# A change to a kernel

A Trainium2 kernel in Tile. Each change is traced through the code before it is run; then its result is given, and at the end why.

## The reference

~~~python
import jax, jax.numpy as jnp
from jax import lax
import numpy as np
D_MODEL = 1024
BATCH = 1
SEQ = 1024
DEPTH = 1
GM_WIDTH = D_MODEL
GM_GROUPS = 8
GM_GROUP_DIM = GM_WIDTH // GM_GROUPS
GM_CHUNK = 128
SSM_D_INNER = 2 * D_MODEL
SSM_HEAD_DIM = 64
SSM_HEADS = SSM_D_INNER // SSM_HEAD_DIM
SSM_GROUPS = 8
SSM_HEADS_PER_GROUP = SSM_HEADS // SSM_GROUPS
SSM_STATE = 128
SSM_CONV = 4
SSM_CHUNK = 128
SSM_CONV_DIM = SSM_D_INNER + 2 * SSM_GROUPS * SSM_STATE
N_BRANCH = 2
SPLITS = (
    GM_WIDTH,
    2 * GM_WIDTH,
    3 * GM_WIDTH,
    3 * GM_WIDTH + SSM_D_INNER,
    3 * GM_WIDTH + SSM_D_INNER + SSM_CONV_DIM,
    3 * GM_WIDTH + SSM_D_INNER + SSM_CONV_DIM + SSM_HEADS,
    3 * GM_WIDTH + SSM_D_INNER + SSM_CONV_DIM + SSM_HEADS + D_MODEL,
)
N_IN = 3 * GM_WIDTH + SSM_D_INNER + SSM_CONV_DIM + SSM_HEADS + N_BRANCH * D_MODEL
EPS = 1e-6
kernel_name = "hybrid_gmlp_ssd_gated_merge"
def rms_norm(x, w):
    xf = x.astype(jnp.float32)
    y = xf * lax.rsqrt(jnp.mean(xf * xf, axis=-1, keepdims=True) + EPS)
    return (y * w.astype(jnp.float32)).astype(x.dtype)
def layer_norm(x, w, b):
    xf = x.astype(jnp.float32)
    mu = jnp.mean(xf, axis=-1, keepdims=True)
    var = jnp.mean(jnp.square(xf - mu), axis=-1, keepdims=True)
    y = (xf - mu) * lax.rsqrt(var + EPS)
    return (y * w.astype(jnp.float32) + b.astype(jnp.float32)).astype(x.dtype)
def spatial_gating(u, v, ln_w, ln_b, w_s, b_s):
    b, s, _ = v.shape
    v = layer_norm(v, ln_w, ln_b)
    v = v.reshape(b, s // GM_CHUNK, GM_CHUNK, GM_GROUPS, GM_GROUP_DIM)
    mask = jnp.tril(jnp.ones((GM_CHUNK, GM_CHUNK), dtype=bool))
    w = jnp.where(mask[None], w_s, jnp.zeros_like(w_s))
    mixed = jnp.einsum('gts,bnsgd->bntgd', w, v) + b_s.T[None, None, :, :, None]
    return u * mixed.reshape(b, s, GM_WIDTH)
def causal_depthwise_conv(x, w, bias):
    k, ch = w.shape
    out = lax.conv_general_dilated(
        x, w[:, None, :], window_strides=(1,), padding=[(k - 1, 0)],
        dimension_numbers=('NWC', 'WIO', 'NWC'), feature_group_count=ch)
    return out + bias
def segsum_exp(a):
    t = a.shape[-1]
    cs = jnp.cumsum(a, axis=-1)
    diff = cs[..., :, None] - cs[..., None, :]
    mask = jnp.tril(jnp.ones((t, t), dtype=bool))
    return jnp.exp(jnp.where(mask, diff, -jnp.inf))
def ssd_scan(x, dt, a, bmat, cmat):
    b, s, h, p = x.shape
    q = SSM_CHUNK
    nc = s // q
    g, r, n = SSM_GROUPS, SSM_HEADS_PER_GROUP, SSM_STATE
    xd = (x * dt[..., None]).reshape(b, nc, q, g, r, p)
    adt = jnp.moveaxis((dt * a).astype(jnp.float32).reshape(b, nc, q, g, r), 2, -1)
    a_cs = jnp.cumsum(adt, axis=-1)
    bc = bmat.reshape(b, nc, q, g, n)
    cc = cmat.reshape(b, nc, q, g, n)
    decay = segsum_exp(adt)
    cb = jnp.einsum('bclgn,bcsgn->bcgls', cc, bc)
    y_diag = jnp.einsum('bcgls,bcgrls,bcsgrp->bclgrp', cb, decay, xd)
    decay_to_end = jnp.exp(a_cs[..., -1:] - a_cs)
    chunk_states = jnp.einsum('bcsgn,bcgrs,bcsgrp->bcgrpn', bc, decay_to_end, xd).astype(jnp.float32)
    chunk_decay = jnp.exp(a_cs[..., -1])
    def step(state, inp):
        cs, cd = inp
        return state * cd[..., None, None] + cs, state
    init = jnp.zeros((b, g, r, p, n), jnp.float32)
    _, prev_states = lax.scan(step, init, (jnp.moveaxis(chunk_states, 1, 0), jnp.moveaxis(chunk_decay, 1, 0)))
    prev_states = jnp.moveaxis(prev_states, 0, 1)
    y_off = jnp.einsum('bclgn,bcgrpn,bcgrl->bclgrp', cc, prev_states, jnp.exp(a_cs))
    return (y_diag + y_off).reshape(b, s, h, p).astype(x.dtype)
def hybrid_layer(x, c, ada_w, ada_b, norm_w, w_in, gm_ln_w, gm_ln_b, gm_ws, gm_bs,
                 conv_w, conv_b, dt_bias, a_log, d_skip, ssm_norm_w, w_proj_a, w_proj_b, w_out):
    b, s, _ = x.shape
    mod = jax.nn.silu(c) @ ada_w + ada_b
    shift, scale, gate = jnp.split(mod, 3, axis=-1)
    h = rms_norm(x, norm_w) * (1 + scale[:, None, :]) + shift[:, None, :]
    proj = h @ w_in
    gm_u, gm_v, gm_z, ssm_z, xbc, dt_raw, g_a, g_b = jnp.split(proj, SPLITS, axis=-1)
    y_a = spatial_gating(jax.nn.gelu(gm_u), jax.nn.gelu(gm_v), gm_ln_w, gm_ln_b, gm_ws, gm_bs) * jax.nn.silu(gm_z)
    xbc = jax.nn.silu(causal_depthwise_conv(xbc, conv_w, conv_b))
    xs, bm, cm = jnp.split(xbc, (SSM_D_INNER, SSM_D_INNER + SSM_GROUPS * SSM_STATE), axis=-1)
    dt = jax.nn.softplus((dt_raw + dt_bias).astype(jnp.float32))
    a = -jnp.exp(a_log.astype(jnp.float32))
    xh = xs.reshape(b, s, SSM_HEADS, SSM_HEAD_DIM)
    y_b = ssd_scan(xh, dt, a, bm.reshape(b, s, SSM_GROUPS, SSM_STATE), cm.reshape(b, s, SSM_GROUPS, SSM_STATE))
    y_b = y_b + xh * d_skip[:, None]
    yz = (y_b.reshape(b, s, SSM_D_INNER) * jax.nn.silu(ssm_z)).reshape(b, s, SSM_GROUPS, SSM_D_INNER // SSM_GROUPS)
    y_b = rms_norm(yz, ssm_norm_w.reshape(SSM_GROUPS, -1)).reshape(b, s, SSM_D_INNER)
    merged = jax.nn.sigmoid(g_a) * (y_a @ w_proj_a) + jax.nn.sigmoid(g_b) * (y_b @ w_proj_b)
    return x + gate[:, None, :] * (merged @ w_out)
def setup_inputs(seed: int = 0) -> dict:
    key = jax.random.key(seed)
    ks = jax.random.split(key, 24)
    nrm = jax.random.normal
    L, D = DEPTH, D_MODEL
    dt0 = jnp.exp(jax.random.uniform(ks[10], (L, SSM_HEADS), minval=np.log(1e-3), maxval=np.log(1e-1)))
    return {
        "x": nrm(ks[0], (BATCH, SEQ, D), jnp.float32),
        "c": nrm(ks[1], (BATCH, D), jnp.float32),
        "ada_w": nrm(ks[2], (L, D, 3 * D), jnp.float32) * D ** -0.5,
        "ada_b": 0.01 * nrm(ks[3], (L, 3 * D), jnp.float32),
        "norm_w": 1.0 + 0.1 * nrm(ks[4], (L, D), jnp.float32),
        "w_in": nrm(ks[5], (L, D, N_IN), jnp.float32) * D ** -0.5,
        "gm_ln_w": 1.0 + 0.1 * nrm(ks[6], (L, GM_WIDTH), jnp.float32),
        "gm_ln_b": 0.01 * nrm(ks[7], (L, GM_WIDTH), jnp.float32),
        "gm_ws": nrm(ks[8], (L, GM_GROUPS, GM_CHUNK, GM_CHUNK), jnp.float32) * GM_CHUNK ** -0.5,
        "gm_bs": 1.0 + 0.1 * nrm(ks[9], (L, GM_GROUPS, GM_CHUNK), jnp.float32),
        "conv_w": nrm(ks[11], (L, SSM_CONV, SSM_CONV_DIM), jnp.float32) * SSM_CONV ** -0.5,
        "conv_b": 0.01 * nrm(ks[12], (L, SSM_CONV_DIM), jnp.float32),
        "dt_bias": dt0 + jnp.log(-jnp.expm1(-dt0)),
        "a_log": jnp.log(jax.random.uniform(ks[13], (L, SSM_HEADS), minval=1.0, maxval=16.0)),
        "d_skip": 1.0 + 0.1 * nrm(ks[14], (L, SSM_HEADS), jnp.float32),
        "ssm_norm_w": 1.0 + 0.1 * nrm(ks[15], (L, SSM_D_INNER), jnp.float32),
        "w_proj_a": nrm(ks[16], (L, GM_WIDTH, D), jnp.float32) * GM_WIDTH ** -0.5,
        "w_proj_b": nrm(ks[17], (L, SSM_D_INNER, D), jnp.float32) * SSM_D_INNER ** -0.5,
        "w_out": nrm(ks[18], (L, D, D), jnp.float32) * D ** -0.5,
        "final_norm_w": 1.0 + 0.1 * nrm(ks[19], (D,), jnp.float32),
    }
def reference(x, c, ada_w, ada_b, norm_w, w_in, gm_ln_w, gm_ln_b, gm_ws, gm_bs, conv_w, conv_b,
              dt_bias, a_log, d_skip, ssm_norm_w, w_proj_a, w_proj_b, w_out, final_norm_w):
    for i in range(DEPTH):
        x = hybrid_layer(x, c, ada_w[i], ada_b[i], norm_w[i], w_in[i], gm_ln_w[i], gm_ln_b[i],
                         gm_ws[i], gm_bs[i], conv_w[i], conv_b[i], dt_bias[i], a_log[i], d_skip[i],
                         ssm_norm_w[i], w_proj_a[i], w_proj_b[i], w_out[i])
    return rms_norm(x, final_norm_w)
_drawn_inputs = setup_inputs
def setup_inputs(seed=0):
    import zlib
    import numpy as np
    out = dict(_drawn_inputs(seed))
    spreads = {}
    factors = {'ada_b': 5.493,
     'gm_ln_w': 3.422,
     'gm_ln_b': 39.527,
     'conv_b': 24.003,
     'd_skip': 20.294,
     'gm_bs': 2.72}
    for name, (base, spread) in spreads.items():
        noise = np.random.default_rng([zlib.crc32(name.encode()), seed]).standard_normal(out[name].shape)
        drawn = base * np.exp(spread * noise) if base else spread * noise
        out[name] = __import__('jax').numpy.asarray(drawn.astype(out[name].dtype))
    for name, factor in factors.items():
        out[name] = (out[name] * factor).astype(out[name].dtype)
    return out
~~~

## The kernel

This version passes the check below. Parts that the changes do not touch are left out, as marked.

~~~python
from contextlib import ExitStack
import concourse.bass as bass
import concourse.tile as tile
from concourse import mybir
from concourse._compat import with_exitstack
from concourse.masks import make_identity
F32 = mybir.dt.float32
F32R = mybir.dt.float32r
I32 = mybir.dt.int32
AF = mybir.ActivationFunctionType
ALU = mybir.AluOpType
PSUM = bass.MemoryType.PSUM
DRAM = bass.MemoryType.DRAM
P = 128
D = 1024
S = 1024
KT = D // P
NCH = S // P
NG = 8
HPG = 4
NH = 32
HD = 64
EPS = 1e-6
# ... lines 24 to 26 left out
COL_DT = 9216
# ... lines 28 to 35 left out
):
    nc = tc.nc
    hand = [False]
    class Engine:
        def __init__(self, e):
            self.e = e
# ... lines 42 to 46 left out
    V, A, G, PE = Engine(nc.vector), Engine(nc.scalar), Engine(nc.gpsimd), nc.tensor
    ctx.enter_context(nc.allow_non_contiguous_dma(reason="small parameter vectors"))
    x, out = x[0], out[0]
    ada_w, w_in, gm_ws, gm_bs = ada_w[0], w_in[0], gm_ws[0], gm_bs[0]
    w_proj_a, w_proj_b, w_out = w_proj_a[0], w_proj_b[0], w_out[0]
    dram = ctx.enter_context(tc.tile_pool(name="dram", bufs=1, space=DRAM))
    def dt_(shape, name):
        return dram.tile(shape, F32, name=name, tag=name)
    acs_d = dt_([NG, 4, HPG, 256], "acs_d")
    rs_d = [dt_([1, S], f"rs_d{g}") for g in range(NG)]
    ss_d = [[dt_([1, 512], f"ss_d{g}_{q}") for q in range(2)] for g in range(NG)]
    v_d = dt_([NCH, P, D], "v_d")
    ya_d = [dt_([P, S], f"ya_d{g}") for g in range(NG)]
    mt_d = [dt_([P, S], f"mt_d{g}") for g in range(NG)]
# ... lines 61 to 67 stand in the diff
    def cst(shape, name, dt=F32):
        return const.tile(shape, dt, name=name, tag=name)
    pin = tc.keep_in_program_order
    def mm(acc, l, r, first=True, last=True):
        pin(PE.matmul(acc, l, r, start=first, stop=last))
    def tp(dst, src, idn):
        pin(PE.transpose(dst, src, idn))
    def f32(t):
        return t.bitcast(F32)
    def move(dst, src):
        pin(nc.sync.dma_start(dst, src))
    load = move
    def store(dst, src):
        A.dma_start(dst, src)
    ident = cst([P, P], "ident")
    make_identity(nc, ident)
    ones = cst([P, P], "ones")
    G.memset(ones, 1.0)
    tri = cst([P, P], "tri")
    G.affine_select(out=tri, in_=ones, compare_op=ALU.is_ge, fill=0.0, base=0,
                    pattern=[[1, P]], channel_multiplier=-1)
# ... lines 89 to 93 left out
        for _ in range(3):
# ... lines 95 to 97 left out
    par = cst([P, P], "par")
# ... lines 99 to 101 left out
    sc = cst([P, KT], "sc")
# ... lines 103 to 106 left out
    ssq = cst([P, NG * NCH], "ssq")
# ... lines 108 to 111 left out
    lnb = par2[:, 56:64]
    hpool = tc.tile_pool(name="hpool", bufs=1, reuse_waits="tile")
    hp = hpool.__enter__()
# ... lines 115 to 134 stand in the diff
    w4p = w4pool.__enter__()
    w4 = [w4p, 6]
# ... lines 137 to 146 stand in the diff
        def aw_tile(n):
            return p0.tile([P, KT, 2, P], F32, name=f"aw{n}", tag="aw", bufs=2)
        dsk = p0.tile([P, NH], F32, name="dsk", tag="dsk")
        hf2 = {}
        def hf_tile(k, h):
            if k not in hf2:
                hf2[k] = wide(f"hf{k}")
            return hf2[k][:, h * 512 : (h + 1) * 512]
        aw[0] = aw_tile(0)
        hfs[0, 0] = hf_tile(0, 0)
        pk = p0.tile([P, P], F32, name="pk", tag="pk")
        V.memset(pk, 0.0)
        scz = p0.tile([P, KT, 32], F32, name="scz", tag="scz")
        V.memset(scz, 0.0)
        pkb = p0.tile([P, 2, P], F32, name="pkb", tag="pkb")
# ... lines 162 to 168 stand in the diff
            if n:
                aw[n] = aw_tile(n)
            for j in range(2):
                load(aw[n][:, :, j, :],
# ... lines 173 to 214 stand in the diff
                q = i % 4
                mm(pm[32 * q : 32 * q + 32, 0:256], scz[:, i, :], aw[n][:, i].rearrange("p j c -> p (j c)"),
                   i < 4, i >= 4)
            row = p0.tile([P, 256], F32, name=f"row{n}", tag="row", bufs=2)
            pin(V.tensor_copy(row, pm[:, 0:256]) if n == 0 else A.copy(row, pm[:, 0:256]))
            mds[n] = row
        def modulation(n):
            k, pm, row = KS[n], pms[n], mds[n]
            for j in range(2):
                mm(pm[:, 256 + j : 257 + j], row[:, j * P : (j + 1) * P], ones[:, 0:1])
            md = p0.tile([P, 2], F32, name=f"md{n}", tag="md", bufs=3)
            pin(V.tensor_add(md[:, 0:1], pm[:, 256:257], par[:, 16 + k : 17 + k]))
# ... lines 227 to 243 stand in the diff
                hh, hl = bop[nm][0][k % 4], bop[nm][1][k % 4]
# ... lines 245 to 308 stand in the diff
            if eng is A:
# ... lines 310 to 355 stand in the diff
                pin(V.tensor_copy((par2, cwt)[i], pp[:, i * P : (i + 1) * P]))
# ... lines 357 to 384 stand in the diff
    wspool = tc.tile_pool(name="wspool", bufs=1, reuse_waits="tile")
    wsp = wspool.__enter__()
    gmpool = tc.tile_pool(name="gmpool", bufs=1, side="right", reuse_waits="tile")
    gm = gmpool.__enter__()
    gxpool = tc.tile_pool(name="gxpool", bufs=1, side="right", reuse_waits="tile")
    gx = gxpool.__enter__()
# ... lines 391 to 405 stand in the diff
        return psum.tile([P, 512], F32, name=name, tag=f"k{at_bank[name]}")
    def release(*names):
        free.extend(at_bank.pop(name) for name in names if name in at_bank)
    def numbered(pool, c):
        for b in range(8):
            pool.tile([P, 512], F32, name=f"{c}{b}_0", tag=f"{c}{b}")
# ... lines 412 to 421 left out
    def wt(name, tag, bufs, dt=F32R):
        return (wsp if tag == "ws" else wp).tile([P, 512], dt, name=name, tag=tag, bufs=bufs)
    def pair_weights(name, c1, c2, pinned=False):
        a = {}
        for nm, col, k0 in (("11", c1, 0), ("21", c2, 0), ("22", c2, 4), ("12", c1, 4)):
# ... lines 427 to 429 left out
        s1, s2, s4 = (wt(f"s{i}{name}", "ws", 8, F32) for i in (1, 2, 4))
        s3 = a["21"]
        parts = {"p1": a["11"], "p5": s1, "p6": s2, "p3": s4, "p2": a["12"], "p7": s3, "p4": a["22"]}
        ops = {}
        def parts_of(*nms):
            for nm in nms:
                if nm not in ops:
                    ops[nm] = wt(f"{nm}{name}h", "wh", 8), wt(f"{nm}{name}l", "wl", 8)
                (hi, lo), t, keep = ops[nm], parts[nm], pin if pinned else lambda i: i
                keep(A.copy(hi, t))
                keep(V.tensor_sub(lo, t, f32(hi)))
# ... lines 441 to 477 stand in the diff
        else:
            V.tensor_add(s1, s3, a["22"])
            V.tensor_sub(s2, s1, a["11"])
            V.tensor_sub(s4, a["12"], s2)
            V.tensor_sub(s3, a["11"], s3)
            parts_of("p1", "p5", "p6", "p3", "p2", "p7", "p4")
        return ops
# ... lines 485 to 496 left out
    def v_load(u):
        nm, k = VU[u]
        vraw[u] = ts = []
        for i, (c, k0) in enumerate(VA[nm]):
            if nm == "p5" and i:
                if k % 2 == 0:
                    vsum["t", k // 2] = gx.tile([P, 2, 512], F32, name=f"s1v{k}", tag="wst", bufs=2)
                t = vsum[k] = vsum["t", k // 2][:, k % 2]
            else:
# ... lines 506 to 512 stand in the diff
        if nm == "p5":
            t = ts[1]
            V.tensor_add(t, t, ts[0])
        elif nm == "p6":
            V.tensor_sub(vsum[k], vsum[k], t)
            t = vsum[k]
        elif nm == "p3":
            V.tensor_sub(t, t, vsum[k])
# ... lines 521 to 528 stand in the diff
        xs += [bank(f"vx{j}") for j in (2, 3)]
        ws = {}
        def place(q, j):
            if j == 0:
                ws[q] = [None, None]
            if j % 2 == 0:
                ws[q][j // 2] = wide(f"v{q}{j // 2}")
            return ws[q][j // 2][:, j % 2 * 512 : (j % 2 + 1) * 512]
        def at(q, j):
            return ws[q][j // 2][:, j % 2 * 512 : (j % 2 + 1) * 512]
        def leave(q, j, h, c):
            t = at(q, j)
            V.bn_stats(bst[:, 4 * h + j, c, :], t)
            if j % 2:
                ch = 4 * h + j - 1
# ... lines 544 to 577 left out
        for n, nm in enumerate(("p1", "p2", "p5", "p6", "p3", "p7", "p4")):
# ... lines 579 to 581 left out
            for j in range(4):
                js = slice(j * P, (j + 1) * P)
                for k in range(4):
                    wh, wl = vops[nm, k]
# ... lines 586 to 599 left out
    def pair(name, ops, done1, done2, after=None, whole=False):
        keep = pin if name in first_c1 and not p2r else lambda i: i
        after = after or (lambda n: None)
        def out(f, *a):
            with tc.high_priority():
                keep(f(*a))
        def p2():
# ... lines 607 to 613 stand in the diff
        after(0)
        py = bank(f"y{name}")
        product(py, ops["p5"], "t1")
        c2 = wide(f"c2{name}") if p2r else None
        p5 = c2[:, 512:1024] if p2r else gm.tile([P, 512], F32, name=f"p5{name}", tag="p5")
        out(A.copy, p5, py)
# ... lines 620 to 639 left out
        def p4():
# ... lines 641 to 647 left out
    bsb = gm.tile([P, D], F32, name="bsb", tag="bsb")
    dta = gm.tile([P, P], F32, name="dta", tag="dta")
    dtb, abc = dta[:, 0:NH], dta[:, NH : 2 * NH]
    first_c1 = {"g2": gx.tile([P, S], F32, name="c1g2", tag="wst", bufs=2)}
    wst = None
    bst = gx.tile([P, NCH, 2, 6], F32, name="bst", tag="bst")
# ... lines 654 to 660 stand in the diff
        sm1 = wide("sm1").rearrange("p (a n) -> p a n", a=4)
        sm2 = wide("sm2").rearrange("p (a n) -> p a n", a=4)
        later(2, dt_part1a, dtt, sm1, sm2)
    def dt_part1a(dtt, sm1, sm2):
        v3 = lambda t: t.rearrange("p (a b) -> p a b", a=NCH)
        bc = lambda t: t.unsqueeze(1).to_broadcast([P, NCH, NH])
        n = NCH * NH
# ... lines 668 to 678 stand in the diff
        later(2, dt_part1b, e, q, pl, dtr, dth, adt)
    def dt_part1b(e, q, pl, dtr, dth, adt):
        V.tensor_scalar_add(q, e, 2.0)
# ... lines 682 to 693 left out
    def dt_part1d(e, pl, dtr, dth, adt):
        v3 = lambda t: t.rearrange("p (a b) -> p a b", a=NCH)
        bc = lambda t: t.unsqueeze(1).to_broadcast([P, NCH, NH])
        V.scalar_tensor_tensor(pl, pl, 1.0, e, op0=ALU.add, op1=ALU.mult)
        V.tensor_scalar(dtr, dtr, 0.0, 0.5, op0=ALU.max, op1=ALU.mult)
# ... lines 699 to 715 left out
    def dt_part3():
        act = wide("act")[0:NH, :]
        for q in range(2):
            pt = bank(f"pact{q}")
# ... lines 720 to 730 left out
        G.affine_select(out=wsn, in_=wsn, compare_op=ALU.is_ge, fill=0.0, base=0,
                        pattern=[[0, NG], [-1, P]], channel_multiplier=1)
# ... lines 733 to 781 left out
        b11, b12, b21, b22 = a[:, 0:512], a[:, 512:1024], b[:, 0:512], b[:, 512:1024]
# ... lines 783 to 808 left out
        hl = pre.tile([P, n, 2, P], F32R, name=f"{name}{i}", tag=name)
# ... lines 810 to 823 left out
        raw = wbr.pop(i)
# ... lines 825 to 839 left out
        for ch in range(NCH):
# ... lines 841 to 908 left out
        for _ in range(2 if len(convs) in (2, 4, 6) else 1):
# ... lines 910 to 917 left out
        def __init__(self, g):
            self.g, self.pre, self.st, self.nxt, self.yz, self.y = g, {}, None, None, {}, {}
            self.raw, self.xs, self.bn, self.z = {}, {}, {}, {}
# ... lines 921 to 1077 left out
        def squares(self, yz, sq, keep=lambda i: i):
# ... lines 1079 to 1137 left out
        return hp.tile([P, 512], dt, name=name, tag=tag or room.pop(0))
# ... lines 1139 to 1141 left out
        tags, at = r
# ... lines 1143 to 1150 left out
    def ya_operand(k, copy=None):
# ... lines 1152 to 1164 left out
    def wa_high(dd, copy=None):
        was[dd] = []
        for i, wr in enumerate(war[dd]):
            wh, wl = turn(wah_r[0], f"wah{dd}_{i}"), turn(wal_r[0], f"wal{dd}_{i}")
# ... lines 1169 to 1171 left out
        for (wh, wl), wr in zip(was[dd], war.pop(dd)):
            V.tensor_sub(wl, wr, f32(wh))
    def beside(n):
# ... lines 1175 to 1179 left out
        elif n == 1:
# ... lines 1181 to 1183 left out
            more = [room.pop(0) for _ in range(2)]
# ... lines 1185 to 1205 left out
            beside(n)
        return done
    todo = jobs + tail
# ... lines 1209 to 1217 stand in the diff
            later(1, mix_load, 0)
        if n == NPRE:
            gate_kept()
            gxpool.__exit__(None, None, None)
            prepool = tc.tile_pool(name="prepool", bufs=1, side="right", reuse_waits="tile")
            pre = prepool.__enter__()
# ... lines 1224 to 1226 left out
        if n == len(jobs):
            while tasks:
                run_tasks()
            prepool.__exit__(None, None, None)
            gmpool.__exit__(None, None, None)
            w4pool.__exit__(None, None, None)
            p2rpool = tc.tile_pool(name="p2r", bufs=1, side="right", reuse_waits="tile")
            p2r = p2rpool.__enter__()
# ... lines 1235 to 1240 stand in the diff
            continue
        if 0 < n < len(todo) - 1:
            nxt = pair_weights(*todo[n + 1][:3])
        if n + 2 == len(todo):
            wspool.__exit__(None, None, None)
            p2xpool = tc.tile_pool(name="p2x", bufs=1, side="right", reuse_waits="tile")
            p2x = p2xpool.__enter__()
            start_ssd()
        if g is not None:
            later(1 if g else 3, mix, g)
            if g + 1 < NG:
                later(7, mix_load, g + 1)
        if n + 1 == len(todo):
# ... lines 1254 to 1260 stand in the diff
    p2q = p2qpool.__enter__()
    tha, kept, lows = {}, {}, []
    def one_low():
        if lows:
            wl, wr, wh = lows.pop(0)
            V.tensor_sub(wl, wr, f32(wh))
# ... lines 1267 to 1272 left out
    def proj_a():
        for dd in range(KT):
# ... lines 1275 to 1277 left out
            for k in range(KT):
                wh, wl = was[dd][k // 4]
# ... lines 1280 to 1312 left out
    ps2 = tc.tile_pool(name="ps2", bufs=1, space=PSUM, reuse_waits="tile")
    psum = ps2.__enter__()
# ... lines 1315 to 1328 left out
        for _ in range(n):
# ... lines 1330 to 1334 left out
    def step(n, *fs):
        for f in fs:
            item(getattr(groups[order[n][0]], f), order[n][1])
# ... lines 1338 to 1385 left out
        nm, k = units[u]
        if nm in fresh:
# ... lines 1388 to 1390 left out
        if nm in WB:
# ... lines 1392 to 1423 left out
        nm, k = units[u]
        if nm in fresh:
            n, h = fresh[nm]
            y_norm(n + k, h)
        b11, b12 = yt[k, 0], yt.get((k, 1))
        b21, b22 = yt.get((KT + k, 0)), yt.get((KT + k, 1))
# ... lines 1430 to 1438 left out
        nm, k = units[u]
        t = source.pop(u)
        hi, lo = turn(bh_r, f"{nm}bh{k}"), turn(bl_r, f"{nm}bl{k}")
        A.copy(hi, t)
        if nm not in WB:
# ... lines 1444 to 1448 left out
        if nm not in WB:
# ... lines 1450 to 1459 left out
        nm, k = units[u]
# ... lines 1461 to 1476 left out
    raw, half_sums = {}, []
# ... lines 1478 to 1498 left out
        V.scalar_tensor_tensor(th, th, 1.0, c, op0=ALU.add, op1=ALU.mult)
# ... lines 1500 to 1552 left out
        elif n in (2, 4, 6, 8):
# ... lines 1554 to 1563 left out
    ps3 = tc.tile_pool(name="ps3", bufs=1, space=PSUM, reuse_waits="tile")
# ... lines 1565 to 1573 left out
        nm, k = OUNITS[u]
# ... lines 1575 to 1577 left out
        nm, k = OUNITS[u]
        lo, hi = wor.pop(u), slot_tile(f"woh{nm}{k}", F32R)
# ... lines 1580 to 1588 left out
    sums, more = [], []
# ... lines 1590 to 1609 left out
    for u, (nm, k) in enumerate(units):
# ... lines 1611 to 1640 left out
    hand[0] = False
# ... lines 1642 to 1649 left out
    junk = slot_tile("junk")
# ... lines 1651 to 1655 left out
    def square(t, part, acc):
        A.activation(junk[:, 0 : part.stop - part.start], rows[t][:, part], AF.Square, accum_out=acc)
# ... lines 1658 to 1746 left out
    for nm in OORDER:
# ... lines 1748 to 1816 left out
~~~

## The check

Each version is built for the chip and then run in the instruction-level simulator with its race detector on. The run must end, and the outputs must be finite and agree with the reference within bounds. A version can fail by a data race, a semaphore race, a deadlock, NaN or inf, wrong values, a read of memory that it has not written, or a refusal by the build. The simulator fills memory that was never written with NaN and refuses most reads of bytes that still belong to an earlier tile. Tile gives a tile its slot at its first write; tiles of one tag take their slots in the order in which the code first writes them, while other ready work may be reordered; a deadlock over slots is found when the kernel is built. The race detector takes semaphore waits and drains, with what follows from them, as order. Queue order serves between TensorE's matmuls and transposes, except in the row-tile case below; on another engine it does not order a compute instruction's write after an earlier compute instruction's read, whatever the distance. It also counts as data races, when nothing orders them, two engines on one PSUM bank and 32-partition quadrant, reads included; two matmuls from different row tiles of one tiling mode into one bank and quadrant; and two Pool instructions in which different Q7 cores both read or both write the same 16 partitions, the cores being counted from each operand's start partition. A wait on an engine's compute instruction covers its earlier compute instructions. Most reads of SBUF or PSUM bytes last written under another tensor's name are refused, padding included.

## Change 1, to the kernel above

~~~diff
--- before.py
+++ after.py
@@ -61,7 +61,7 @@
     yb_d = [dt_([P, S], f"yb_d{n}") for n in range(2 * NG)]
     wo_d = [dt_([P, 7, 512], f"wo_d{k}") for k in range(4)]
     th_d = dt_([2 * D, S], "th_d")
-    dt_d = dt_([2 * NH, S], "dt_d")
+    dt_d = dt_([P, 512], "dt_d")
     wb_d = [dram.tile([P, 5, 2, 512], F32, name=f"wb_d{k}", tag=f"wb_d{k}") for k in range(KT)]
     s_d = [dt_([P, 4, 6, 256], f"s_d{g}") for g in range(NG)]
     const = ctx.enter_context(tc.tile_pool(name="const", bufs=1))
@@ -115,20 +115,41 @@
     BANKS = (1, 2, 0, 4, 3, 6, 5, 7)
     BN = ("b11", "t1", "t2", "b22", "t3", "b21", "t4")
     bop = {}
+    class Operands:
+        def __init__(self, nm, v):
+            self.nm, self.v, self.tiles = nm, v, {}
+        def __getitem__(self, k):
+            if k not in self.tiles:
+                name = f"{self.nm}{self.v}{k}"
+                self.tiles[k] = hp.tile([P, 512], F32R, name=name, tag=name)
+            return self.tiles[k]
     for nm in BN:
-        bop[nm] = [[hp.tile([P, 512], F32R, name=f"{nm}{v}{k}", tag=f"{nm}{v}{k}") for k in range(4)] for v in "hl"]
+        bop[nm] = [Operands(nm, v) for v in "hl"]
+        for k in range(3):
+            for ops in bop[nm]:
+                ops[k]
     KS = (0, 4, 1, 5, 2, 6, 3, 7)
-    W0 = 288
     NB0 = 3
     ps0 = tc.tile_pool(name="ps0", bufs=1, space=PSUM)
     psum0 = ps0.__enter__()
     def ax(name, tag="pm"):
-        return psum0.tile([P, 512], F32, name=name, tag=tag, bufs=1)
+        return psum0.tile([P, 512], F32, name=name, tag=tag)
     hfs = {}
-    def last_split(nm):
-        hi, lo, t = bop[nm][0][3], bop[nm][1][3], hfs[{"t1": (3, 0), "t2": (7, 1), "t3": (3, 1), "t4": (7, 0)}[nm]]
-        pin(A.copy(hi, t))
-        pin(V.tensor_sub(lo, t, f32(hi)))
+    def high(nm, k, t):
+        pin(A.copy(bop[nm][0][k], t))
+    def low(nm, k, t):
+        pin(V.tensor_sub(bop[nm][1][k], t, f32(bop[nm][0][k])))
+    def sums_of(k):
+        b11, b12, b21, b22 = hfs[k, 0], hfs[k, 1], hfs[k + 4, 0], hfs[k + 4, 1]
+        diff = lambda d, l, r: pin(V.tensor_sub(d, l, r))
+        return {
+            "s1": lambda: diff(b11, b12, b11), "s2": lambda: diff(b12, b22, b12),
+            "s3": lambda: diff(b22, b22, b11), "s4": lambda: diff(b21, b21, b22),
+            "h1": lambda: high("t1", k, b11), "h3": lambda: high("t3", k, b12),
+            "h2": lambda: high("t2", k, b22), "h4": lambda: high("t4", k, b21),
+            "l1": lambda: low("t1", k, b11), "l3": lambda: low("t3", k, b12),
+            "l2": lambda: low("t2", k, b22), "l4": lambda: low("t4", k, b21),
+        }
     edge = ctx.enter_context(tc.tile_pool(name="edge", bufs=1, side="right"))
     edge.tile([P, 120], F32, name="edge", tag="edge")
     w4pool = tc.tile_pool(name="w4pool", bufs=1, side="right", reuse_waits="tile")
@@ -137,10 +158,11 @@
     def wide(name, dt=F32):
         return w4[0].tile([P, S], dt, name=name, tag="w4", bufs=w4[1])
     with tc.tile_pool(name="p0", bufs=1, reuse_waits="tile") as p0:
-        pxs = {(0, 0): ax("px0_0", "px")}
-        pp = ax("pp")
-        accw = [psum0.tile([P, 1024], F32, name=f"acc{i}", tag=f"acc{i}") for i in range(NB0)]
-        accs = [[t[:, 0:512], t[:, 512:1024]] for t in accw]
+        pxs = {(n, 0): ax(f"px{n}_0", f"px{n}") for n in range(2)}
+        pxs[7, 0] = ax("px7_0")
+        accs = [None] + [[psum0.tile([P, 512], F32, name=f"acc{i}{h}", tag=f"acc{i}{h}") for h in range(2)]
+                         for i in range(1, NB0)]
+        acc_dt = psum0.tile([P, 512], F32, name="acc0", tag="acc0")
         xt = [p0.tile([P, D], F32, name=f"x{t}", tag=f"x{t}") for t in range(NCH)]
         aw, wk = {}, {}
         pms, mds, hhs = {}, {}, {}
@@ -162,7 +184,7 @@
         V.memset(pkb[:, 0], 0.0)
         at = 0
         for src, n in [(c, 8), (norm_w, 8), (ada_b, 24)]:
-            load(pk[at : at + n, :], src[0].rearrange("(r q) -> r q", q=P))
+            pin(nc.scalar.dma_start(pk[at : at + n, :], src[0].rearrange("(r q) -> r q", q=P)))
             at += n
         def load_aw(n):
             k = KS[n]
@@ -173,42 +195,34 @@
                      ada_w[:, j * D + k * P : j * D + (k + 1) * P].rearrange("(k p) c -> p k c", p=P))
         def load_w0(n):
             k = KS[n]
-            raw = p0.tile([P, W0], F32, name=f"w0r{n}", tag="w0r", bufs=2)
-            wd = p0.tile([P, 2 * NH], F32R, name=f"w0d{n}", tag="w0d", bufs=2)
+            raw = p0.tile([P, NH + 256], F32, name=f"w0r{n}", tag="w0r", bufs=2)
             hi, lo = (p0.tile([P, 256], F32R, name=f"w0{v}{n}", tag=f"w0{v}", bufs=2) for v in "hl")
-            load(raw, w_in[k * P : (k + 1) * P, COL_DT : COL_DT + W0])
-            wk[n] = (raw, wd, hi, lo)
+            load(raw, w_in[k * P : (k + 1) * P, COL_DT : COL_DT + NH + 256])
+            wk[n] = (raw, hi, lo)
         def split_w0(n):
-            raw, wd, hi, lo = wk[n]
-            pin(A.copy(hi, raw[:, NH:W0]))
-            pin(A.copy(wd[:, 0:NH], raw[:, 0:NH]))
-            pin(V.tensor_sub(lo, raw[:, NH:W0], f32(hi)))
-            pin(V.tensor_sub(wd[:, NH:], raw[:, 0:NH], f32(wd[:, 0:NH])))
+            raw, hi, lo = wk[n]
+            pin(A.copy(hi, raw[:, NH:]))
+            pin(V.tensor_copy(dtw[:, KS[n]], raw[:, 0:NH]))
+            pin(V.tensor_sub(lo, raw[:, NH:], f32(hi)))
         def load_x(ts):
             for t in ts:
                 load(xt[t], x[t * P : (t + 1) * P, :])
-        load_x(range(4))
+        load_x(range(NCH))
+        load_w0(0)
         load_aw(0)
-        load_w0(0)
-        load_x(range(4, NCH))
         load_aw(1)
         load_w0(1)
-        at = 0
-        for src, n in [(conv_b, 32), (ssm_norm_w, 16), (gm_ln_w, 8), (gm_ln_b, 8)]:
-            load(pkb[at : at + n, 0], src[0].rearrange("(r q) -> r q", q=P))
-            at += n
-        load(pkb[:, 1], conv_w[0].rearrange("k (i q) -> (k i) q", q=P))
+        dtw = p0.tile([P, KT, NH], F32, name="dtw", tag="dtw")
+        idle = [accs[2][0][:, 384:512]]
         def warm(n):
             for _ in range(n):
-                mm(accs[2][1][:, 0:P], ident, ones)
-        tp(pp[:, 0:P], pk, ident)
-        pin(V.tensor_copy(par, pp[:, 0:P]))
-        warm(36)
-        pin(V.tensor_scalar_add(par[:, 24:32], par[:, 24:32], 1.0))
-        pin(A.activation(sc, par[:, 0:8], AF.Tanh, scale=0.5))
-        pin(V.scalar_tensor_tensor(sc, sc, 1.0, par[:, 0:8], op0=ALU.add, op1=ALU.mult))
-        pin(V.tensor_scalar_mul(sc, sc, 0.5))
-        pin(V.tensor_copy(scz[:, :, 0:1], sc.unsqueeze(2)))
+                mm(idle[0], ident, ones)
+        def parameters():
+            pin(V.tensor_scalar_add(par[:, 24:32], par[:, 24:32], 1.0))
+            pin(A.activation(sc, par[:, 0:8], AF.Tanh, scale=0.5))
+            pin(V.scalar_tensor_tensor(sc, sc, 1.0, par[:, 0:8], op0=ALU.add, op1=ALU.mult))
+            pin(V.tensor_scalar_mul(sc, sc, 0.5))
+            pin(V.tensor_copy(scz[:, :, 0:1], sc.unsqueeze(2)))
         def matvec(n):
             pms[n] = pm = ax(f"pm{n}")
             for i in range(KT):
@@ -227,17 +241,29 @@
             pin(V.scalar_tensor_tensor(md[:, 1:2], pm[:, 257:258], par[:, 24 + k : 25 + k], par[:, 8 + k : 9 + k],
                                        op0=ALU.add, op1=ALU.mult))
             mds[n] = md
-        def transposes(n, h, between=0):
-            k = KS[n]
-            px = pxs[n, h] if n + h == 0 else ax(f"px{n}_{h}", "px")
+        def transpose(n, h, i):
+            tp(pxs[n, h][:, i * P : (i + 1) * P], xt[4 * h + i][:, KS[n] * P : (KS[n] + 1) * P], ident)
+        def transposes(n, h):
             for i in range(4):
-                warm(between if i else 0)
-                tp(px[:, i * P : (i + 1) * P], xt[4 * h + i][:, k * P : (k + 1) * P], ident)
-            pxs[n, h] = px
-        def rows_of_h(n, h):
-            k, md, px = KS[n], mds[n], pxs[n, h]
+                transpose(n, h, i)
+        turned = {}
+        homes = {(1, 0): ("b11", 0), (1, 1): ("b11", 1)}
+        homes |= {(n, h): (("b21", "b22")[h], n - 2) for n in (2, 3) for h in range(2)}
+        homes |= {(n, h): (f"t{n - 3}", h) for n in range(4, KT) for h in range(2)}
+        def keep(n, h, eng):
+            if n:
+                nm, v = homes[n, h]
+                t = hp.tile([P, 512], F32, name=f"turned{n}{h}", tag=f"{nm}{'hl'[v]}3")
+            else:
+                if not h:
+                    turned[0] = p0.tile([P, 2, 512], F32, name="turned0", tag="x3")
+                t = turned[0][:, h]
+            turned[n, h] = t
+            pin((A.copy if eng is A else V.tensor_copy)(t, pxs[n, h]))
+        def rounded(n, h, direct=False):
+            k, md, px = KS[n], mds[n], turned.get((n, h), pxs.get((n, h)))
             if k < 4 and h:
-                b12 = wide(f"b12_{k}", F32R)
+                b12 = p0.tile([P, S], F32R, name=f"b12_{k}", tag=f"x{k - 1}") if k else wide("b12_0", F32R)
                 hh, hl = b12[:, 0:512], b12[:, 512:1024]
             else:
                 nm = ("b11" if k < 4 else ("b21", "b22")[h])
@@ -245,64 +271,38 @@
             if n + h:
                 hfs[k, h] = hf_tile(k, h)
             hf = hfs[k, h]
-            if n + h:
+            if direct:
+                pin(A.activation(hh, px, AF.Identity, scale=md[:, 1:2], bias=md[:, 0:1]))
+                pin(V.tensor_scalar(hf, px, md[:, 1:2], md[:, 0:1], op0=ALU.mult, op1=ALU.add))
+            else:
                 pin(A.activation(hf, px, AF.Identity, scale=md[:, 1:2], bias=md[:, 0:1]))
                 pin(A.copy(hh, hf))
-            else:
-                pin(V.tensor_scalar(hf, px, md[:, 1:2], md[:, 0:1], op0=ALU.mult, op1=ALU.add))
-                pin(V.tensor_copy(hh, hf))
-            pin(V.tensor_sub(hl, hf, f32(hh)))
             hhs[n, h] = (hh, hl)
-        def t_split(nm, k, t):
-            hi, lo = bop[nm][0][k], bop[nm][1][k]
-            A.copy(hi, t)
-            V.tensor_sub(lo, t, f32(hi))
-        def t_first(k):
-            b11, b12 = hfs[k, 0], hfs[k, 1]
-            V.tensor_sub(b11, b12, b11)
-            t_split("t1", k, b11)
-        def t_second(k):
-            b11, b12, b22 = hfs[k, 0], hfs[k, 1], hfs[k + 4, 1]
-            V.tensor_sub(b12, b22, b12)
-            V.tensor_sub(b22, b22, b11)
-        def t_third(k):
-            b21, b22 = hfs[k + 4, 0], hfs[k + 4, 1]
-            V.tensor_sub(b21, b21, b22)
-            t_split("t2", k, b22)
-        def t_parts(k):
-            t_split("t3", k, hfs[k, 1])
-            t_split("t4", k, hfs[k + 4, 0])
-        def last_sums(step):
-            b11, b12, b21, b22 = hfs[3, 0], hfs[3, 1], hfs.get((7, 0)), hfs.get((7, 1))
-            if step == 0:
-                V.tensor_sub(b11, b12, b11)
-            elif step == 1:
-                pin(V.tensor_sub(b12, b22, b12))
-                pin(V.tensor_sub(b22, b22, b11))
-                last_split("t1")
-            else:
-                pin(V.tensor_sub(b21, b21, b22))
+        def remainder(n, h):
+            hh, hl = hhs[n, h]
+            pin(V.tensor_sub(hl, hfs[KS[n], h], f32(hh)))
         def first_products(n):
-            raw, wd, wh, wl = wk[n]
+            raw, wh, wl = wk[n]
             for h in halves(n):
                 hh, hl = hhs[n, h]
                 for m, (lw, r) in enumerate(((wh, hh), (wl, hh), (wh, hl))):
                     for i in (1, 2):
                         mm(accs[i][h], lw[:, i * P - P : i * P], r, n + m == 0, n == KT - 1 and m == 2)
                         yield
-                for nd, r in ((2 * NH, hh), (NH, hl))[:: 1 if n == 0 else -1]:
-                    mm(accs[0][h][0:nd, :], wd[:, 0:nd], r, n == 0 and r is hh, n == KT - 1 and r is hh)
-                    yield
+        def dt_products(j):
+            for q, (h, i) in enumerate(((0, 0), (0, 1), (1, 0), (1, 1))):
+                n = 2 * j + i
+                mm(acc_dt[32 * q : 32 * q + 32, :], dtw[:, KS[n]], hfs[KS[n], h], j == 0, j == 3)
         def halves(n):
             return (0, 1) if KS[n] < 4 else (1, 0)
-        sq0 = p0.tile([P, NCH], F32, name="sq0", tag="sq0")
-        rs = p0.tile([P, NCH], F32, name="rs", tag="rs")
+        sq0, rs, epst = (ssq[:, i * NCH : (i + 1) * NCH] for i in range(3))
+        pin(G.memset(epst, EPS))
         junk = p0.tile([P, D], F32, name="junk", tag="junk")
         def square(t):
-            pin(A.activation(junk, xt[t], AF.Square, accum_out=sq0[:, t : t + 1]))
+            pin(A.activation(junk, xt[t], AF.Square, scale=D ** -0.5, accum_out=sq0[:, t : t + 1]))
         def factors(t):
             bs = slice(t, t + 1)
-            pin(V.tensor_scalar(sq0[:, bs], sq0[:, bs], 1.0 / D, EPS, op0=ALU.mult, op1=ALU.add))
+            pin(G.tensor_tensor(sq0[:, bs], sq0[:, bs], epst[:, bs], op=ALU.add))
             pin(G.tensor_tensor(rs[:, bs], sq0[:, bs], nhalf[:, bs], op=ALU.pow))
         def normed(t, half, eng):
             part = xt[t][:, half * 512 : (half + 1) * 512]
@@ -310,46 +310,78 @@
                 pin(A.mul(part, part, rs[:, t : t + 1]))
             else:
                 pin(V.tensor_scalar_mul(part, part, rs[:, t : t + 1]))
-        for t in range(4):
+        def scaled(t):
             square(t)
             factors(t)
-            normed(t, 0, V)
-        transposes(0, 0)
+            for half in range(2):
+                normed(t, half, V)
+        for n, b in ((2, acc_dt), (3, accs[1][1]), (4, accs[2][1]), (5, accs[1][0]), (6, accs[2][0])):
+            pxs[n, 0] = b
+        warm(12)
+        for t in range(4):
+            scaled(t)
+            if t == 1:
+                tp(idle[0], pk, ident)
+                pin(V.tensor_copy(par, idle[0]))
+                idle[0] = acc_dt[:, 384:512]
+            for n in range(KT):
+                transpose(n, 0, t)
+            if t < 3:
+                warm(2)
+        def begun(t):
+            square(t)
+            factors(t)
+        def ended(t):
+            for half in range(2):
+                normed(t, half, V)
+        scaled(4)
+        begun(5)
+        keep(2, 0, A)
+        keep(0, 0, V)
+        ended(5)
+        parameters()
+        begun(6)
+        keep(3, 0, A)
+        keep(4, 0, V)
+        pxs[0, 1], pxs[1, 1] = ax("px0_1", "px0"), acc_dt
+        for i in range(2):
+            for n in range(2):
+                transpose(n, 1, i)
+        ended(6)
+        begun(7)
+        keep(5, 0, A)
+        keep(6, 0, V)
+        keep(7, 0, A)
+        pxs[2, 1], pxs[3, 1], pxs[4, 1], pxs[5, 1] = accs[1][1], accs[2][1], accs[1][0], accs[2][0]
+        for n in range(6):
+            for i in range(2 if n < 2 else 0, 3):
+                transpose(n, 1, i)
+        ended(7)
+        split_w0(0)
+        load_w0(2)
         matvec(0)
-        split_w0(0)
-        warm(3)
+        load_aw(2)
+        for n in (0, 4, 5, 1, 2, 3):
+            transpose(n, 1, 3)
+        keep(0, 1, A)
+        keep(4, 1, A)
+        keep(5, 1, V)
         modulation(0)
-        warm(8)
-        rows_of_h(0, 0)
-        for t in range(4, NCH):
-            square(t)
-        for t in (4, 5, 6):
-            factors(t)
-        for t, half in ((0, 1), (4, 0), (5, 0), (6, 0)):
-            normed(t, half, V)
-        factors(7)
-        normed(1, 1, V)
-        normed(7, 0, V)
-        for t in range(4, NCH):
-            normed(t, 1, V)
-        for t in (2, 3):
-            normed(t, 1, A)
-        def prepare(n):
-            if n == 1:
-                return {
-                    8: lambda: (warm(4), transposes(0, 1, 2), rows_of_h(0, 1), matvec(1)),
-                    10: lambda: transposes(1, 1),
-                    11: lambda: (modulation(1), rows_of_h(1, 1), split_w0(1)),
-                    16: lambda: (transposes(1, 0), rows_of_h(1, 0)),
-                }
-            a, b = halves(n)
-            return {
-                2: lambda: (matvec(n), transposes(n, a)),
-                6: lambda: (modulation(n), rows_of_h(n, a)),
-                14: lambda: (transposes(n, b), rows_of_h(n, b)),
-            }
+        rounded(0, 0, True)
+        remainder(0, 0)
+        rounded(0, 1, True)
+        remainder(0, 1)
+        keep(2, 1, A)
+        keep(3, 1, A)
+        keep(1, 1, V)
+        at = 0
+        for src, n in [(conv_b, 32), (ssm_norm_w, 16), (gm_ln_w, 8), (gm_ln_b, 8)]:
+            load(pkb[at : at + n, 0], src[0].rearrange("(r q) -> r q", q=P))
+            at += n
+        load(pkb[:, 1], conv_w[0].rearrange("k (i q) -> (k i) q", q=P))
+        load(dsk, d_skip.to_broadcast([P, NH]))
         def small_parameters():
-            pp = ax("pp1")
+            pp = acc_dt
             for i in range(2):
                 tp(pp[:, i * P : (i + 1) * P], pkb[:, i], ident)
             for i in range(2):
@@ -357,28 +389,50 @@
             for hh in range(2):
                 part = slice(hh * HD, (hh + 1) * HD)
                 pin(V.tensor_copy(dskt[part, :], dsk.rearrange("p (i h) -> p i h", h=2)[part, :, hh]))
-        sums = {(6, 8): [(last_sums, 0)], (7, 2): [(last_sums, 1)], (7, 5): [(last_sums, 2)]}
-        sums |= {(5, 7): [(t_first, 2)], (5, 13): [(t_second, 2)], (6, 2): [(t_third, 2)], (6, 5): [(t_parts, 2)]}
-        for k in range(2):
-            sums[2 * k + 1, 7] = [(t_first, k)]
-            sums[2 * k + 1, 13] = [(t_second, k)]
-            sums[2 * k + 2, 7] = [(t_third, k)]
-            sums[2 * k + 2, 13] = [(t_parts, k)]
+        def step(n, at):
+            odd, more = n % 2, n + 1 < KT
+            sums = sums_of(n // 2 - 1) if n > 1 else {}
+            before = sums_of(n // 2 - 2) if n > 3 and not odd else {}
+            def do(s, *names):
+                for nm in names if s else ():
+                    s[nm]()
+            if at == 1 and more:
+                matvec(n + 1)
+                split_w0(n + 1)
+                if n in (0, 2):
+                    m = 6 + n // 2
+                    pxs[m, 1] = ax(f"px{m}_1", f"px{n // 2}")
+                    transposes(m, 1)
+                if n and not odd:
+                    dt_products(n // 2 - 1)
+                    modulation(n + 1)
+                if n + 3 < KT:
+                    load_aw(n + 3)
+                    load_w0(n + 3)
+                do(before, "h4")
+                if odd:
+                    do(sums, "h3")
+            elif at == 4 and more:
+                a, b = halves(n + 1)
+                if odd or not n:
+                    modulation(n + 1)
+                rounded(n + 1, a)
+                do(sums, *(("l1", "s4") if odd else ("s1", "s2")))
+                remainder(n + 1, a)
+                rounded(n + 1, b)
+                do(before, "l4")
+                if odd:
+                    do(sums, "l3")
+                remainder(n + 1, b)
+                do(sums, *(("h2", "l2") if odd else ("h1", "s3")))
+            elif at == 1:
+                do(sums, "l1")
+            elif at == 8 and not more:
+                dt_products(3)
         for n in range(KT):
-            todo = prepare(n + 1) if n + 1 < KT else {}
             for at, _ in enumerate(first_products(n), 1):
-                if at == 1 and n + 2 < KT:
-                    load_aw(n + 2)
-                    load_w0(n + 2)
-                if at == 1 and n == 1:
-                    load(dsk, d_skip.to_broadcast([P, NH]))
-                if at in todo:
-                    todo[at]()
-                for f, kk in sums.get((n, at), ()):
-                    f(kk)
-                if at == 2 and 0 < n < KT - 1:
-                    split_w0(n + 1)
-                if n == 4 and at == 8:
+                step(n, at)
+                if n == 1 and at == 11:
                     small_parameters()
     wpool = tc.tile_pool(name="wpool", bufs=1, reuse_waits="tile")
     wp = wpool.__enter__()
@@ -391,15 +445,16 @@
     def first_gate(i):
         sg = wide(f"sg{i}")
         for h in range(2):
-            A.activation(sg[:, h * 512 : (h + 1) * 512], accs[i][h], AF.Tanh, scale=0.5)
+            pin(A.activation(sg[:, h * 512 : (h + 1) * 512], accs[i][h], AF.Tanh, scale=0.5))
         later(1 + i, store, th_d[(i - 1) * P : i * P, :], sg)
     def first_dt():
-        dtt = wide("dtt")[0 : 2 * NH, :]
-        for h in range(2):
-            pin(V.tensor_copy(dtt[:, h * 512 : (h + 1) * 512], accs[0][h][0 : 2 * NH, :]))
+        dtt = wide("dtt")[:, 0:512]
+        pin(V.tensor_copy(dtt, acc_dt))
         later(2, store, dt_d, dtt)
     free, at_bank = [], {}
     def bank(name):
+        if first_banks:
+            return first_banks.pop(0)
         if not free and not at_bank:
             return psum.tile([P, 512], F32, name=name, tag="bk", bufs=6)
         at_bank[name] = free.pop(0)
@@ -441,37 +496,64 @@
         if pinned:
             for nm in parts:
                 ops[nm] = wt(f"{nm}{name}h", "wh", 8), wt(f"{nm}{name}l", "wl", 8)
-            parts_of("p1")
+            last, early = sums_of(3), sums_of(2)
+            def do(group, *names):
+                for nm in names:
+                    group[nm]()
+            def hi(nm):
+                pin(A.copy(ops[nm][0], parts[nm]))
+            def lo(nm):
+                pin(V.tensor_sub(ops[nm][1], parts[nm], f32(ops[nm][0])))
+            hi("p1")
+            lo("p1")
+            do(last, "s1")
             pin(V.tensor_add(s1, s3, a["22"]))
-            first_dt()
-            parts_of("p5")
+            do(last, "h1")
+            hi("p5")
             pin(V.tensor_sub(s2, s1, a["11"]))
-            last_split("t2")
-            parts_of("p6")
-            first_gate(1)
-            first_gate(2)
+            pin(V.tensor_sub(s4, a["12"], s2))
+            do(last, "s2", "s3")
+            do(early, "h2")
+            hi("p6")
+            hi("p3")
+            do(last, "h2", "l1")
+            lo("p5")
             def stage(n):
                 if n == 0:
-                    pin(V.tensor_sub(s4, a["12"], s2))
-                    parts_of("p3")
+                    pin(V.tensor_sub(s3, a["11"], s3))
+                    do(early, "l2", "h3")
+                    do(last, "l2")
+                    lo("p6")
                 elif n == 1:
-                    parts_of("p2")
-                    pin(V.tensor_sub(s3, a["11"], s3))
-                    last_split("t3")
+                    do(early, "s4")
+                    do(last, "s4")
+                    lo("p3")
+                    do(last, "h3")
+                    hi("p7")
+                    do(early, "l3")
+                    do(last, "l3")
+                    first_gate(1)
                 elif n == 2:
-                    parts_of("p7")
-                    last_split("t4")
-                    parts_of("p4")
+                    lo("p7")
+                    hi("p2")
+                    lo("p2")
+                    do(early, "h4", "l4")
+                    do(last, "h4")
+                    hi("p4")
                     for k in range(4):
                         v_load(k)
                 elif n == 3:
+                    do(last, "l4")
+                    lo("p4")
+                    first_gate(2)
+                    first_dt()
                     for k in range(2):
-                        v_parts(k)
+                        v_parts(k, pin)
                     for k in range(4, 6):
                         v_load(k)
                 elif n == 4:
                     for k in range(2, 4):
-                        v_parts(k)
+                        v_parts(k, pin)
                     for k in range(6, 8):
                         v_load(k)
             ops["after"] = stage
@@ -506,7 +588,7 @@
                 t = wt(f"v{nm}{k}{i}", "ws", 8, F32)
             load(t, w_in[(k0 + k) * P : (k0 + k + 1) * P, COL_V + c * 512 : COL_V + (c + 1) * 512])
             ts.append(t)
-    def v_parts(u):
+    def v_parts(u, keep=lambda i: i):
         nm, k = VU[u]
         ts = vraw.pop(u)
         t = ts[0]
@@ -521,8 +603,8 @@
         elif nm == "p7":
             V.tensor_sub(t, t, ts[1])
         vops[nm, k] = hi, lo = wt(f"v{nm}{k}h", "wh", 8), wt(f"v{nm}{k}l", "wl", 8)
-        A.copy(hi, t)
-        V.tensor_sub(lo, t, f32(hi))
+        keep(A.copy(hi, t))
+        keep(V.tensor_sub(lo, t, f32(hi)))
     def v_all(name, following):
         xs = [psum.tile([P, 512], F32, name=f"vx{j}", tag="px", bufs=2) for j in range(2)]
         ys = [bank(f"vy{j}") for j in range(4)]
@@ -607,7 +689,7 @@
             pz = bank(f"z{name}")
             product(pz, ops["p2"], "b21")
             out(V.tensor_add, c1[:, 0:512], c1[:, 0:512], pz)
-        px = psum.tile([P, 512], F32, name=f"x{name}", tag="px", bufs=2)
+        px = first_banks.pop(0) if first_banks else psum.tile([P, 512], F32, name=f"x{name}", tag="px", bufs=2)
         product(px, ops["p1"], "b11")
         c1 = first_c1.pop(name) if name in first_c1 else wide(f"c1{name}")
         out(A.copy, c1[:, 0:512], px)
@@ -654,7 +736,7 @@
     mv = gx.tile([P, NCH, 2], F32, name="mv", tag="mv")
     vr = gx.tile([P, 3, NCH], F32, name="vr", tag="vr")
     def dt_part1():
-        dtt = wide("dtt2")[0 : 2 * NH, :]
+        dtt = wide("dtt2")[:, 0:512]
         load(dtt, dt_d)
         load(dtb, dt_bias.to_broadcast([P, NH]))
         load(abc, a_log.to_broadcast([P, NH]))
@@ -668,11 +750,12 @@
         e, q, pl, dtr = (sm1[:, i] for i in range(4))
         dth, adt = sm2[:, 0], sm2[:, 1]
         pt = bank("pdtt")
-        for ch in range(NCH):
-            tp(pt[:, 2 * ch * NH : 2 * (ch + 1) * NH], dtt[:, ch * P : (ch + 1) * P], ident[0 : 2 * NH, 0 : 2 * NH])
-        p4 = pt.rearrange("p (a v b) -> p v a b", a=NCH, v=2)
-        A.copy(v3(q), p4[:, 1])
-        V.tensor_tensor(v3(dtr), p4[:, 0], v3(q), op=ALU.add)
+        for i in range(4):
+            tp(pt[:, i * P : (i + 1) * P], dtt[:, i * P : (i + 1) * P], ident)
+        p5 = pt.rearrange("p (i h v b) -> p h v i b", i=4, h=2, v=2)
+        v4 = lambda t: t.rearrange("p (h i b) -> p h i b", h=2, i=4)
+        A.copy(v4(q), p5[:, :, 1])
+        V.tensor_tensor(v4(dtr), p5[:, :, 0], v4(q), op=ALU.add)
         V.tensor_tensor(v3(dtr), v3(dtr), bc(dtb), op=ALU.add)
         V.scalar_tensor_tensor(e, dtr, -1.0, dtr, op0=ALU.mult, op1=ALU.max)
         A.activation(e, e, AF.Exp, scale=-1.0)
@@ -1209,9 +1292,7 @@
     NPRE = 19
     pre = None
     ops = pair_weights(*todo[0][:3], pinned=True)
-    ps0.__exit__(None, None, None)
-    ps1 = tc.tile_pool(name="ps1", bufs=1, space=PSUM, reuse_waits="tile")
-    psum = ps1.__enter__()
+    first_banks = [ax(f"{c}g2", tag) for c, tag in (("x", "pm"), ("y", "px0"), ("z", "px1"))]
     p2r = None
     for n, (name, _, _, d1, d2, g) in enumerate(todo):
         if n == 3:
@@ -1235,6 +1316,9 @@
             w4[:] = [p2r, 4]
             first_c1[name] = wide(f"c1{name}")
         if n == 1:
+            ps0.__exit__(None, None, None)
+            ps1 = tc.tile_pool(name="ps1", bufs=1, space=PSUM, reuse_waits="tile")
+            psum = ps1.__enter__()
             nxt = []
             v_all(name, lambda: nxt.append(pair_weights(*todo[2][:3])))
             ops = nxt[0]
@@ -1254,7 +1338,9 @@
             hand[0] = True
             pair(name, ops, with_last(5, d1), with_last(6, d2), beside, True)
         else:
+            hand[0] = n == 0
             pair(name, ops, d1, d2, ops.get("after"), n in (0, len(jobs) - 1))
+            hand[0] = False
         ops = nxt if n else None
     wpool.__exit__(None, None, None)
     p2qpool = tc.tile_pool(name="p2q", bufs=1, side="right", reuse_waits="tile")
~~~

### Trace

1. Hunks in order.
 - `dt_d` becomes [P,512].
 - `bop` becomes lazy `Operands`; index 3 is created on demand in tags `…h3`/`…l3`. `ax` loses `bufs=1`. `sums_of` replaces the T-sum helpers.
 - PSUM: `px0`, `px1`, `pm`, four `acc{i}{h}` tags, `acc0`.
 - `pk` loads on the scalar queue; `w0d` goes and `dtw` comes; `warm` writes `idle[0]`.
 - `keep` copies transposes into `hp` tags or `x3`; `b12_k` moves to `x{k-1}` for k≥1.
 - `dt_products` writes four quadrants of `acc_dt`; `sq0`, `rs`, `epst` become slices of `ssq`.
 - A new transpose schedule, a new `step`, pinned gates, dt layout [128,512].
 - `first_banks`; `pair_weights` in stages; `v_parts` takes `keep`; `ps0` closes at n==1; `hand[0]` is true in pair 0.

2. PSUM count. pm 1, px0 1, px1 1, acc10, acc11, acc20, acc21 4, acc0 1: eight 2 KiB banks of eight. `bufs=1` is the pool's own value.

3. First half of transposes. Homes: n=0 px0, 1 px1, 2 `acc_dt`, 3 acc11, 4 acc21, 5 acc10, 6 acc20, 7 pm. Column block t is written for t=0..3. Does `warm` damage a block? At t=0 it writes acc20[:,384:512], block 3 of n=6. At t=1 `pk` is transposed there and copied to `par`; `idle[0]` then becomes `acc_dt[:,384:512]`, block 3 of n=2. Warms run only for t<3, and block 3 of both is written at t=3. A warm's start flag clears bits, not data, and no transpose here accumulates.

4. Second half. Each bank must be saved first: (0,1) takes px0 after `keep(0, 0, V)`; (1,1) takes `acc_dt` after `keep(2, 0, A)`; (2,1) takes acc11 after `keep(3,0)`; (3,1) acc21 after `keep(4,0)`; (4,1) acc10 after `keep(5,0)`; (5,1) acc20 after `keep(6,0)`. pm0 follows `keep(7,0)`. Blocks i=0,1 for n<2 come first, then i=2 for n<2 and 0..2 for n=2..5, then i=3 for all six: complete. (6,1) is `px6_1` in px0 at step 0, after `keep(0,1)`; (7,1) is `px7_1` in px1 at step 2.

5. Is (1,0) lost, as no `keep(1,0)` exists? `turned.get((n, h), pxs.get((n, h)))` falls to px1. `rounded(1,0)` runs at step 0 at 4, before step 2 reuses px1. (6,1) and (7,1) also read PSUM by ScalarE alone. The two-engine `direct` reads are only for n=0, whose source is `turned[0]` in SBUF, so no bank is shared.

6. Homes of kept tiles. turned0 in x3: all eight transposes of xt[3] precede it. turned11 in b11l3, n=2,3 in b21/b22 h3/l3, n=4..7 in t1..t4. First k=3 writers: b11 at n=6, b21/b22 at n=7, and t1..t4 in `sums_of(3)` after the loop. turned11 is read at n=1; turned20..31 at n=2,3. turned40..51 are read by n=5; turned60 and turned70 by n=6 and 7. Every read precedes the successor's first write in code order, and the first writes of each tag keep that order.

7. xt reuse. b12_1..3 sit in x0..x2, read only by the h=0 transposes, all issued. (6,1) and (7,1) read xt[4..7], not reused. b12 is read only by `first_products`, inside p0.

8. Tag w4, six slots. First writes: hf0, b12_0, hf4, hf1, hf5, hf2 fill them. hf6 (step 4) takes b12_0's slot, dead after n=0. hf3 (step 5) takes hf0's, last read by l3(0) at step 3. hf7 (step 6) takes hf4's, last read by l4(0) at step 4. sg1 follows hf1 (l3 at step 5) or hf5 (l4 at step 6). sg2 and dtt come at stage 3, when hf2 and hf6 are also dead. No cycle.

9. In-place sums. For k=0: dt_products(0) at step 2 at 1; s1, s2 at 4, h1, s3 after; step 3 h3, l1, s4, l3, h2, l2; step 4 h4, l4. The raw values reach `dt_products` before s1. j=1 at step 4 and j=2 at step 6 do likewise; j=3 runs at step 7 at 8, before `last` s1. For k=2: s1, s2, h1, s3 at step 6, l1 at step 7, then h2, l2, h3, s4, l3, h4, l4 in the stages. For k=3 the stages hold s1,h1,s2,s3,h2,l1,l2,s4,h3,l3,h4,l4. None is missing, and the algebra equals the old t_first to t_parts.

10. dt layout. q orders (h,i)=(0,0),(0,1),(1,0),(1,1); quadrant q sums K tiles 4i..4i+3 for row half h. After transpose, `(i h v b)` gives half h, part v, block i; chunk is 4h+i, as `v4` writes. `dtw[:, KS[n]]` is filled by `split_w0(n)` before each use: n=7 at step 6. Four different column tiles take disjoint quadrants, each with its own start. `small_parameters` uses `acc_dt` at step 1 at 11, after `keep(1,1)` and before dt_products(0), whose start clears bits.

11. Rings. aw has 2: matvec(n+1) precedes load_aw(n+3) at each step. raw: split_w0(n+1) precedes load_w0(n+3). w0h/w0l n+1 reuse n-1, whose products are already issued. pm(n+1) comes after modulation(n): steps 0 and odd at 4, even steps at 1 before the next matvec.

12. Statistics. Scale 2^-5 squared is 1/1024, so `accum_out` is the mean; epst adds EPS on Pool, same start partitions, then pow. The `ssq` use overlaps only with its later users, unprinted.

13. First pair. x takes pm, y px0, z px1; `first_banks` has three entries and the printed pair asks for x, y and z. Is `psum` asked for before n==1? The lines of the rest of `pair` are left out; the printed ones do not ask. Gates and `acc_dt` are read by stage 3, before `ps0.__exit__`.

14. Operand readiness. p1 hi/lo and p5 hi/lo precede their products; t1 h/l is complete for k=2 (step 7) and k=3. p6/t2 completes in stage 0, p3 and t3 in stage 1, p7 and p2 in stage 2, p4 and t4 in stage 3. Formerly p2 was ready at stage 1 and p4 at stage 2. The places of `after(1)` to `after(4)` are left out. A p2 between stages 1 and 2 would read unwritten bytes; this stays an open risk, not a finding.

15. `hand[0]` true in pair 0 meets `pin(A.copy…)`, possibly ordering an instruction twice. The wrapper's body is left out. Likewise the later dt store against `dt_part1`'s load depends on unprinted task queuing. Neither supports a failure.

16. No printed line yields a fault. The riskiest new access is the reuse of banks that hold transposed x, closed by the `keep` calls preceding the `pxs[…, 1]` assignments and, for px1, by `rounded(1,0)` at step 0. The remaining doubt is the unprinted stage positions. The forecast is a pass.

Verdict before the run: it passes the check (chance of passing: 75 in 100).

### Result

The version passed the check.

## Why change 1 passed

A near version gave wrong values:

~~~text
output 0 (1, 1024, 1024): relative error 4.571e-01 (under 2e-2 is asked for); farthest at (0, 242, 703): -3.344764232635498 for 2.248962640762329
~~~

From that version to this one:

~~~diff
--- before.py
+++ after.py
@@ -513,5 +513,5 @@
             pin(V.tensor_sub(s2, s1, a["11"]))
             pin(V.tensor_sub(s4, a["12"], s2))
-            do(last, "s3")
+            do(last, "s2", "s3")
             do(early, "h2")
             hi("p6")
@@ -525,5 +525,4 @@
                     do(last, "l2")
                     lo("p6")
-                    do(last, "s2")
                 elif n == 1:
                     do(early, "s4")
~~~

The place that could break most easily is the in-place chain on K tile 3. There `s1` turns `b11` into b12 - b11. Then `s3`, `diff(b22, b22, b11)`, overwrites `b22`, while `s2`, `diff(b12, b22, b12)`, needs the original `b22`. So `s2` must precede `s3`. The passing version keeps this with `do(last, "s2", "s3")`. Both are pinned `V.tensor_sub` instructions on the same tiles, and Tile orders them as written.

The near version calls only `do(last, "s3")` there and puts `do(last, "s2")` after `lo("p6")` in stage 0. At that point `b22` already holds b22 - b12 + b11. So `b12` becomes b11 - b12 + b22 - b12 instead of b22 - b12, off by b11 - b12. `h3` and `l3` then split that into operand `t3` of K tile 3. Every access is still ordered and written, so nothing but the comparison complains: relative error 4.571e-01 against 2e-2, all values finite. The message names no instruction, but these lines are the only difference. The rule, read the old value before overwriting it in place, comes from the code.

On a chip. No chip run of this version is shown, and a pass in the simulator leaves that open.

The trace in hindsight. Step 9 decided it: it lists K tile 3 as "s1,h1,s2,s3" and K tile 2 with `s2` before `s3`, though it asserts the algebra without writing it out. Its "the stages" is loose: `h2` of K tile 2 and `s1`, `h1`, `s2`, `s3`, `h2`, `l1` of K tile 3 are issued in `pair_weights` itself, before stage 0.

Step 7 is false twice. "b12 is read only by `first_products`": `remainder` also reads it through `f32(hh)`, still inside `p0`. "read only by the h=0 transposes": `square` and `normed` read x0..x2 too, before them.

Step 3, "Warms run only for t<3": `warm(12)` also runs before the loop, into block 3 of acc20, harmlessly.

Steps 13 to 15 rested on left-out lines. The pass settles that the later p2 and p4 readiness, `first_banks`, `hand[0]` and the dt store and load hold in this build.

To carry over. When in-place difference chains are split into separately scheduled pieces, write out the value each buffer holds after every piece, for each index including the last, and check that each piece reads the value it needs of a source before another piece overwrites that value.
